# A change to a kernel

A Trainium2 kernel in Tile. Each change is traced through the code before it is run; then its result is given, and at the end why.

## The inputs

From the reference program:

~~~python
D_MODEL = 1024
BATCH = 1
SEQ = 256
DEPTH = 1
GRID_W = 64
DA_HEADS = 4
DA_HEAD_DIM = 64
DA_V_DIM = 2 * DA_HEAD_DIM
DA_WIDTH = DA_HEADS * DA_V_DIM
Q_BLOCK = 128
ROPE_THETA = 10000.0
NA_HEADS = 8
NA_HEAD_DIM = 64
NA_WIDTH = NA_HEADS * NA_HEAD_DIM
NA_KH_MAX = 8
NA_KW = 16
N_BRANCHES = 2
IN_COLS = 3 * DA_WIDTH + 3 * NA_WIDTH + N_BRANCHES * D_MODEL
IN_SPLITS = (DA_WIDTH, 2 * DA_WIDTH, 3 * DA_WIDTH,
             3 * DA_WIDTH + NA_WIDTH, 3 * DA_WIDTH + 2 * NA_WIDTH,
             3 * DA_WIDTH + 3 * NA_WIDTH)
N_EXPERTS = 32
TOP_K = 4
D_EXPERT = 1024
SWIGLU_ALPHA = 1.702
SWIGLU_LIMIT = 7.0
MOE_BLOCK = 256
LN_EPS = 1e-5
RMS_EPS = 1e-5
DEEPNORM_ALPHA = (2 * DEPTH) ** 0.25
DEEPNORM_BETA = (8 * DEPTH) ** -0.25
kernel_name = "hybrid_diffattn_natten_moe_deepnorm"
_drawn_inputs = setup_inputs
def setup_inputs(seed: int = 0) -> dict:
    key = jax.random.key(seed)
    ks = jax.random.split(key, 24)
    L = DEPTH
    f32 = jnp.float32
    def nrm(k, shape, s):
        return jax.random.normal(k, shape, f32) * s
    col_scale = jnp.concatenate([
        jnp.ones((2 * DA_WIDTH,), f32), jnp.full((DA_WIDTH,), DEEPNORM_BETA, f32),
        jnp.ones((2 * NA_WIDTH,), f32), jnp.full((NA_WIDTH,), DEEPNORM_BETA, f32),
        jnp.ones((N_BRANCHES * D_MODEL,), f32)])
    return {
        "x": nrm(ks[0], (BATCH, SEQ, D_MODEL), 1.0),
        "w_in": nrm(ks[1], (L, D_MODEL, IN_COLS), D_MODEL ** -0.5) * col_scale,
        "b_in": nrm(ks[2], (L, IN_COLS), 0.02),
        "lambda_q1": nrm(ks[3], (L, DA_HEAD_DIM), 0.1),
        "lambda_k1": nrm(ks[4], (L, DA_HEAD_DIM), 0.1),
        "lambda_q2": nrm(ks[5], (L, DA_HEAD_DIM), 0.1),
        "lambda_k2": nrm(ks[6], (L, DA_HEAD_DIM), 0.1),
        "subln_g": 1.0 + nrm(ks[7], (L, DA_V_DIM), 0.02),
        "rpb": nrm(ks[8], (L, NA_HEADS, 2 * NA_KH_MAX - 1, 2 * NA_KW - 1), 0.02),
        "w_branch_da": nrm(ks[9], (L, DA_WIDTH, D_MODEL), DA_WIDTH ** -0.5),
        "w_branch_na": nrm(ks[10], (L, NA_WIDTH, D_MODEL), NA_WIDTH ** -0.5),
        "w_out": nrm(ks[11], (L, D_MODEL, D_MODEL), D_MODEL ** -0.5) * DEEPNORM_BETA,
        "ln1_g": 1.0 + nrm(ks[12], (L, D_MODEL), 0.02),
        "ln1_b": nrm(ks[13], (L, D_MODEL), 0.02),
        "w_router": nrm(ks[14], (L, D_MODEL, N_EXPERTS), D_MODEL ** -0.5),
        "b_router": nrm(ks[15], (L, N_EXPERTS), 0.01),
        "w_mlp1": nrm(ks[16], (L, N_EXPERTS, D_MODEL, 2 * D_EXPERT), D_MODEL ** -0.5),
        "b_mlp1": nrm(ks[17], (L, N_EXPERTS, 2 * D_EXPERT), 0.02),
        "w_mlp2": nrm(ks[18], (L, N_EXPERTS, D_EXPERT, D_MODEL), D_EXPERT ** -0.5) * DEEPNORM_BETA,
        "b_mlp2": nrm(ks[19], (L, N_EXPERTS, D_MODEL), 0.02),
        "ln2_g": 1.0 + nrm(ks[20], (L, D_MODEL), 0.02),
        "ln2_b": nrm(ks[21], (L, D_MODEL), 0.02),
    }
def setup_inputs(seed=0):
    import zlib
    import numpy as np
    out = dict(_drawn_inputs(seed))
    spreads = {}
    factors = {'lambda_q1': 4.462,
     'lambda_k1': 3.372,
     'lambda_q2': 47.733,
     'subln_g': 4.156,
     'rpb': 48.772,
     'b_router': 3.014,
     'b_mlp1': 8.0,
     'b_mlp2': 6.504,
     'ln2_g': 8.718,
     'ln2_b': 8.107}
    for name, (base, spread) in spreads.items():
        noise = np.random.default_rng([zlib.crc32(name.encode()), seed]).standard_normal(out[name].shape)
        drawn = base * np.exp(spread * noise) if base else spread * noise
        out[name] = __import__('jax').numpy.asarray(drawn.astype(out[name].dtype))
    for name, factor in factors.items():
        out[name] = (out[name] * factor).astype(out[name].dtype)
    return out
~~~

## The kernel

This version passes the check below. Parts that the changes do not touch are left out, as marked.

~~~python
import math
from contextlib import ExitStack
import concourse.bass as bass
import concourse.tile as tile
from concourse import mybir
from concourse._compat import with_exitstack
from concourse.masks import make_identity
F32 = mybir.dt.float32
F32R = mybir.dt.float32r
I32 = mybir.dt.int32
AF = mybir.ActivationFunctionType
ALU = mybir.AluOpType
AX = mybir.AxisListType
T = 256
D = 1024
NE = 32
CAP = 64
RING = 5
SPL = 2
ALPHA = 2.0 ** 0.25
LN_EPS = 1e-5
LAM_INIT = 0.8 - 0.6 * math.exp(-0.3 * 0)
LIMIT = 7.0
SIG = 1.702
NEG = -1.0e30
@with_exitstack
def block_kernel(ctx: ExitStack, tc: tile.TileContext, x, xT, w_in, cols_in, b_v, lam_v,
# ... lines 28 to 30 left out
    keep = ctx.enter_context(tc.tile_pool(name="keep", bufs=1))
    ringp = ctx.enter_context(tc.tile_pool(name="ring", bufs=RING))
    splp = ctx.enter_context(tc.tile_pool(name="spl", bufs=SPL))
    big = ctx.enter_context(tc.tile_pool(name="big", bufs=1))
    pp = ctx.enter_context(tc.tile_pool(name="pp", bufs=1, space=bass.MemoryType.PSUM))
    def act(o, i, f=AF.Copy, **kw):
        return nc.scalar.activation(o, i, f, **kw)
    def tt(o, a, b, op):
        return nc.vector.tensor_tensor(out=o, in0=a, in1=b, op=op)
    def bc(src, parts=128):
        n = src.shape[-1]
        return bass.AP(tensor=src.tensor, offset=src.offset, ap=[[0, parts], [1, n]])
# ... lines 43 to 53 left out
    def m1c(e, u):
        return w1[e, u * 256:(u + 1) * 256, :].rearrange("(p r) c -> p r c", p=128)
    def m2c(e, u):
        return w2[e, u * 512:(u + 1) * 512, :].rearrange("(p k) c -> p k c", p=128)
# ... lines 58 to 64 left out
    ring = {}
    home = {}
    def spl_tile():
        return splp.tile([128, 4096], F32, name="ring2", tag="sp")
    def ring_tile():
        return ringp.tile([128, 4096], F32, name="ring")
    def feed(where=ring_tile):
# ... lines 72 to 78 left out
        if 2 * u < N1:
            for i in (2 * u, 2 * u + 1):
# ... lines 81 to 87 left out
                elif i < 3:
                    for j in range(2):
                        nc.sync.dma_start(v[:, 2 * j:2 * j + 2], src[:, 2 * j:2 * j + 2])
                        if i == 1:
                            load_x(2 + j)
                else:
                    nc.sync.dma_start(v, src)
            return
        kind, e, c = expert_unit(u)
        if kind == "m1":
            nc.sync.dma_start(t.rearrange("p (r c) -> p r c", r=2), m1c(e, c // 2))
        else:
            v, src = t.rearrange("p (k c) -> p k c", k=4), m2c(e, c // 2)
            cuts = (0, 4) if e < NE - 1 else (0, 2, 4) if c == 0 else (0, 2, 3, 4)
            for a, b in zip(cuts, cuts[1:]):
                nc.sync.dma_start(v[:, a:b], src[:, a:b])
    def expert_unit(u):
        return seq[2 * u - N1]
    half = [N1 // 2]
    queue.remove(N1 // 2)
    lnt = []
    def feed_half(s):
        if s == 0 and N1 // 2 in home:
            half[0] = queue.pop(0) if queue else None
        u = half[0]
        if u is None:
            return
        home[u] = "half"
        kind, e, c = expert_unit(u)
        t = ring[2 * u + s] = big.tile([128, 2048], F32, name="ring5", tag=("nh", "xl")[s])
# ... lines 118 to 121 left out
    def refill(i):
        where = home[i // 2]
        if where == "half" and len(queue) < 64:
            if i % 2 == 0:
                load_ln2(big.tile([128, 2, D], F32, name="ln2", tag="nh"))
            else:
                lnt.append(big.tile([128, 2, D], F32, name="fin", tag="xl"))
        elif where == "half":
            feed_half(i % 2)
        elif i % 2:
            feed(where)
    parts = {}
    def split_tile():
        t = splp.tile([128, 2, 2, 1024], F32R, name="sp", tag="sp")
        return [[t[:, u, n] for n in range(2)] for u in range(2)]
    def split(i, also=lambda q: None):
        if i < N1 and (i, 0) not in parts:
            t = split_tile()
            for u in range(2):
                s = ring[i][:, u * 1024:(u + 1) * 1024]
                ws = t[u]
                act(ws[0], s)
                tt(ws[1], s, ws[0].bitcast(F32), ALU.subtract)
                also(2 + u)
                k = chunks[i][1] // 2
                parts[i, u] = [w.rearrange("p (k c) -> p k c", k=k) for w in ws]
    def wsplit(i):
        k = chunks[i][1] // 2
        p = [parts.pop((i, u)) for u in range(2)]
        return [lambda r, cols=slice(None), n=n: p[r // k][n][:, r % k, cols] for n in range(2)]
    ident = keep.tile([128, 128], F32, name="ident")
    lstrict = keep.tile([128, 128], F32, name="lstrict")
    ones = keep.tile([128, 128], F32, name="ones")
    eps = keep.tile([128, 1], F32, name="eps")
    warm = keep.tile([128, 1], F32, name="warm")
    maskM = keep.tile([128, 2, NE], F32, name="maskM")
    gates = keep.tile([128, 2, NE], F32, name="gates")
    posm = keep.tile([128, 2, NE], F32, name="posm")
    most = keep.tile([1, 1], I32, name="most")
    wr = keep.tile([128, 8, NE], F32, name="wr")
    br = keep.tile([2, 2, NE], F32, name="br")
    brs = keep.tile([128, 2, NE], F32, name="brs")
    gbx = keep.tile([128, 2, 8], F32, name="gbx")
# ... lines 165 to 170 left out
    def preload(f, after):
        act(warm[0:1], after, f, scale=0.0, bias=eps[0:1])
    after = {}
    def at(key, f, *a):
        after.setdefault(key, []).append((f, a))
    def run_after(key):
        for f, a in after.pop(key, ()):
            f(*a)
    p1_scope = ctx.enter_context(ExitStack())
    p1 = p1_scope.enter_context(tc.tile_pool(name="p1", bufs=1))
    xTt = big.tile([128, 8, T], F32, name="xTt", tag="an")
    col = keep.tile([128, 57], F32, name="col")
    binT, gcol, g1col, b1col = col[:, 0:40], col[:, 40:41], col[:, 41:49], col[:, 49:57]
    cst = p1.tile([128, 2 * T + 64], F32, name="cst")
    cs = cst[:, 0:2 * T].rearrange("p (a t) -> p a t", a=2)
    msk = cst[:, 2 * T:]
    lamt = p1.tile([128, 4, 64], F32, name="lamt")
    def load_x(q):
        nc.sync.dma_start(xTt[:, 2 * q:2 * q + 2],
                          xT[256 * q:256 * q + 256, :].rearrange("(k p) t -> p k t", p=128))
    p = pp.tile([128, 512], F32, name="tp", bufs=1)
# ... lines 192 to 200 left out
    XH = big.tile([128, 8, T], F32R, name="XH", tag="xh")
    XL = big.tile([128, 8, T], F32R, name="XL", tag="xl")
    def split_x(q):
        s = slice(2 * q, 2 * q + 2)
        act(XH[:, s], xTt[:, s])
        tt(XL[:, s], xTt[:, s], XH[:, s].bitcast(F32), ALU.subtract)
# ... lines 207 to 215 left out
    nlam = p1.tile([128, 1], F32, name="nlam")
    bvd = p1.tile([128, 4], F32, name="bvd")
    lt = p1.tile([128, 2, 64], F32, name="lt")
    ls = p1.tile([128, 2], F32, name="ls")
    def neg_lam():
        tt(lt[:, 0], lamt[:, 0], lamt[:, 1], ALU.mult)
        tt(lt[:, 1], lamt[:, 2], lamt[:, 3], ALU.mult)
        nc.vector.tensor_reduce(out=ls, in_=lt, axis=AX.X, op=ALU.add)
        act(ls, ls, AF.Exp)
        tt(nlam, ls[:, 1:2], ls[:, 0:1], ALU.subtract)
        nc.vector.tensor_scalar(nlam, nlam, -LAM_INIT, None, op0=ALU.add)
        nc.vector.tensor_scalar(gcol, gcol, 1.0 - LAM_INIT, None, op0=ALU.mult)
        nc.vector.scalar_tensor_tensor(out=bvd, in0=binT[:, 8:12], scalar=nlam, in1=binT[:, 8:12],
                                       op0=ALU.mult, op1=ALU.add)
    qq = big.tile([128, 2, 8, T], F32, name="qq", tag="qq")
    qk_da, qk_na = qq[:, 0], qq[:, 1]
    vv = big.tile([128, 2, 2, 512], F32, name="vv", tag="v")
    vt = [vv[:, j] for j in range(2)]
    pj = {}
    def proj_t(i):
        g, s = divmod(i, 2)
        wh, wl = wsplit(i)
        if s == 0:
            pj[g] = pp.tile([128, 4, T], F32, name="pj", bufs=2)
# ... lines 240 to 247 left out
    def proj_v(i):
        g, s = divmod(i, 2)
        wh, wl = wsplit(i)
        if s == 0:
            pj[g] = pp.tile([128, 2, 512], F32, name="pj", bufs=2)
# ... lines 253 to 260 left out
    def evac_t(g, dst, f=AF.Identity):
        for c in range(4):
            act(dst[:, c], pj[g][:, c], f, bias=binT[:, 4 * g + c:4 * g + c + 1])
    def rope(dst, g):
        cb = cs[:, 0:1].to_broadcast([128, 2, T])
        for u in range(2):
            qb = p1.tile([128, 2, T], F32, name="qb", tag="pr", bufs=2)
# ... lines 268 to 270 left out
            tm = p1.tile([128, 2, T], F32, name="tm", tag="w", bufs=2)
# ... lines 272 to 278 left out
    def evac_v(g, j):
        act(vt[j], pj[g])
    SC, W, WT = {}, {}, {}
    aTsq = big.tile([128, 2, 4, T], F32, name="aTsq", tag="nh")
    aT, sq = aTsq[:, 0], aTsq[:, 1]
    PV = {}
    def da_scores(h):
        for c in range(2):
            SC[h, c] = pp.tile([128, 2, T], F32, name="sc", bufs=2)
        for q in range(2):
            for c in range(2):
                cc = slice(c * 64, (c + 1) * 64)
                nc.tensor.matmul(SC[h, c][:, q], lhsT=qk_da[cc, h, q * 128:(q + 1) * 128],
                                 rhs=qk_da[cc, 4 + h, :], start=True, stop=True)
    def da_softmax(h):
        pr = {}
        sms = {}
        for c in range(2):
            sc = SC.pop((h, c))
            sm = sms[c] = p1.tile([128, 4, 2], F32, name="sm", bufs=4)
            nc.vector.tensor_reduce(out=sm[:, 0], in_=sc, axis=AX.X, op=ALU.max)
            nc.vector.tensor_scalar(sm[:, 1], sm[:, 0], -0.125, None, op0=ALU.mult)
            pr[c] = p1.tile([128, 2, T], F32, name="pr", bufs=2)
# ... lines 302 to 305 left out
        W[h] = p1.tile([128, 2, T], F32, name="w", bufs=2)
# ... lines 307 to 311 left out
    def w_transpose(key):
        w = W.pop(key)
        tp = pp.tile([128, 2, T], F32, name="tp", bufs=1)
        for q in range(2):
            for k in range(2):
                nc.tensor.transpose(tp[:, k, q * 128:(q + 1) * 128], w[:, q, k * 128:(k + 1) * 128], ident)
        WT[key] = p1.tile([128, 2, T], F32, name="wt", bufs=2)
        act(WT[key], tp)
    def da_pv(h):
        wt = WT.pop(h)
        pv = pp.tile([128, T], F32, name="pv", bufs=1)
        for k in range(2):
            nc.tensor.matmul(pv, lhsT=vt[0][:, k, h * 128:(h + 1) * 128], rhs=wt[:, k],
                             start=(k == 0), stop=(k == 1))
        act(aT[:, h], pv, AF.Identity, bias=bvd[:, h:h + 1])
        act(sq[:, h], aT[:, h], AF.Square)
    AA = big.tile([128, 2, 4, T], F32R, name="AA", tag="an")
    AH, AL = AA[:, 0], AA[:, 1]
    def da_norm(u):
        hh = slice(2 * u, 2 * u + 2)
        ms = pp.tile([128, 2, T], F32, name=("tp", "pv")[u], bufs=1)
        nc.tensor.matmul(ms, lhsT=ones, rhs=sq[:, hh], start=True, stop=True)
        rs = p1.tile([128, 2, T], F32, name="tm", tag="w", bufs=2)
        act(rs, ms, AF.Sqrt, scale=1.0 / 128.0, bias=eps)
        nc.vector.reciprocal(out=rs, in_=rs)
        nc.vector.scalar_tensor_tensor(out=rs, in0=aT[:, hh], scalar=gcol, in1=rs,
                                       op0=ALU.mult, op1=ALU.mult)
        act(AH[:, hh], rs)
        tt(AL[:, hh], rs, AH[:, hh].bitcast(F32), ALU.subtract)
    NB = {}
    def na_bias(h):
        NB[h] = p1.tile([128, 2, T], F32, name="nb", bufs=3)
        nc.sync.dma_start(NB[h], rpbx[h].rearrange("(q p) k -> p q k", p=128))
        v = NB[h].rearrange("p q (r c) -> p (q r) c", c=64)
        nc.gpsimd.tensor_tensor(out=v, in0=v, in1=msk[:, None, :].to_broadcast([128, 8, 64]), op=ALU.add)
    def na_scores(p):
        for s in range(2):
            SC["n", 2 * p + s] = pp.tile([128, 2, T], F32, name="sc", bufs=2)
        for q in range(2):
            for s in range(2):
                rr = slice(s * 64, s * 64 + 64)
                nc.tensor.matmul(SC["n", 2 * p + s][:, q], lhsT=qk_na[rr, p, q * 128:(q + 1) * 128],
                                 rhs=qk_na[rr, 4 + p, :], start=True, stop=True)
    def na_softmax(h):
        sc = SC.pop(("n", h))
        nb = NB.pop(h)
        s = p1.tile([128, 2, T], F32, name="pr", bufs=2)
        nc.vector.scalar_tensor_tensor(out=s, in0=sc, scalar=0.125, in1=nb, op0=ALU.mult, op1=ALU.add)
        sm = p1.tile([128, 4, 2], F32, name="sm", bufs=4)
        nc.vector.tensor_reduce(out=sm[:, 0], in_=s, axis=AX.X, op=ALU.max)
        nc.vector.tensor_scalar(sm[:, 1], sm[:, 0], -1.0, None, op0=ALU.mult)
        if h == 7:
            late["zero"] = keep.tile([128, 1], F32, name="zero")
            nc.vector.tensor_scalar(late["zero"], sm[:, 1, 1:2], 0.0, None, op0=ALU.mult)
        w = p1.tile([128, 2, T], F32, name="w", bufs=2)
# ... lines 367 to 372 left out
    NN = []
    def na_alloc():
        n = big.tile([128, 2, 4, T], F32R, name="NN", tag="nh")
        NN.extend((n[:, 0], n[:, 1]))
    def na_pv(p):
        wt = [WT.pop(("n", 2 * p + s)) for s in range(2)]
        pv = pp.tile([128, T], F32, name="pv", bufs=1)
        for k in range(2):
            for s in range(2):
                h = 2 * p + s
                nc.tensor.matmul(pv[s * 64:s * 64 + 64], lhsT=vt[1][:, k, h * 64:(h + 1) * 64], rhs=wt[s][:, k],
                                 start=(k == 0), stop=(k == 1), skip_group_check=True)
        b = binT[:, 20 + p:21 + p]
        act(NN[0][:, p], pv, AF.Identity, bias=b)
        nc.vector.scalar_tensor_tensor(out=NN[1][:, p], in0=pv, scalar=b, in1=NN[0][:, p].bitcast(F32),
                                       op0=ALU.add, op1=ALU.subtract)
    G = {}
    YB = {}
    MT = {}
    def gate_alloc(n):
        G[n] = qq[:, "ab".index(n)]
    def gate(n, g, half, f):
        evac_t(g, G[n][:, 4 * half:4 * half + 4], f)
    def branch(i):
# ... lines 397 to 399 left out
        y = pp.tile([128, 4, T], F32, name="pj", bufs=2)
# ... lines 401 to 408 left out
    def gate_a(half):
        y = YB[half, 0]
        for u in range(2):
            g = slice(4 * half + 2 * u, 4 * half + 2 * u + 2)
            tt(G["a"][:, g], G["a"][:, g], y[:, 2 * u:2 * u + 2], ALU.mult)
    def merge(half):
        y = YB[half, 1]
        if half == 0:
            MT["h"] = big.tile([128, 8, T], F32R, name="MH", tag="xh")
            MT["l"] = big.tile([128, 8, T], F32R, name="ML", tag="xl")
        gb = G["b"]
        for u in range(2):
            g = slice(4 * half + 2 * u, 4 * half + 2 * u + 2)
            tt(gb[:, g], gb[:, g], y[:, 2 * u:2 * u + 2], ALU.mult)
            tt(gb[:, g], gb[:, g], G["a"][:, g], ALU.add)
            act(MT["h"][:, g], gb[:, g])
            tt(MT["l"][:, g], gb[:, g], MT["h"][:, g].bitcast(F32), ALU.subtract)
    OUT = {}
    def outproj(steps):
        ws = {s: wsplit(24 + s) for s in steps}
        if 0 in steps:
            for t in range(2):
                for h in range(2):
                    nm = ("sc", "sc", "tp", "pv")[2 * t + h]
                    OUT[t, h] = pp.tile([128, 512], F32, name=nm, bufs=2 if nm == "sc" else 1)
# ... lines 434 to 446 left out
    def late_loads():
        late["x"] = big.tile([128, 2, D], F32, name="xres", tag="an")
        nc.sync.dma_start(late["x"], x.rearrange("(q p) d -> p q d", p=128))
    def router_loads():
        nc.sync.dma_start(wr, w_router.rearrange("(k p) e -> p k e", p=128))
        nc.sync.dma_start(br[0:1, 0], b_router.rearrange("(o e) -> o e", o=1))
        for j, src in enumerate((ln1_g, ln1_b)):
            nc.sync.dma_start(gbx[:, j].rearrange("p (c r) -> p c r", r=2), src.rearrange("(c p r) -> p c r", p=128, r=2))
    def router_fold():
        p = pp.tile([128, 512], F32, name="tp", bufs=1)
# ... lines 457 to 459 left out
        p = pp.tile([128, 512], F32, name="tp", bufs=1)
# ... lines 461 to 505 left out
    for i in range(N1):
# ... lines 507 to 524 left out
        if i == 18:
            p1_scope.close()
            p2 = ctx.enter_context(tc.tile_pool(name="p2", bufs=1))
            p2b = ctx.enter_context(tc.tile_pool(name="p2b", bufs=1))
            last = ctx.enter_context(tc.tile_pool(name="last", bufs=1))
            feed(lambda: last.tile([128, 4096], F32, name="ring4"))
        if i == 23:
            feed_half(0)
            feed(lambda: big.tile([128, 4096], F32, name="ring3", tag="qq"))
    slot = p2.tile([128, CAP], F32, name="slot")
    slotp = p2.tile([128, 1], F32, name="slotp")
    stack = p2.tile([128, NE], F32R, name="stack")
# ... lines 537 to 546 left out
    st = [keep.tile([128, 2, 6], F32, name="bnst", bufs=2) for t in range(2)]
    mv = [keep.tile([128, 4], F32, name="bnmv", bufs=2) for t in range(2)]
    def cut(h):
        return slice(h * 512, (h + 1) * 512)
    def residual(t, h):
        v = xn[:, t, cut(h)]
        nc.vector.scalar_tensor_tensor(out=v, in0=v, scalar=ALPHA, in1=OUT[t, h], op0=ALU.mult, op1=ALU.add)
        nc.vector.bn_stats(out=st[t][:, h, :], in_=v)
    def moments(t):
        m = mv[t]
        nc.vector.bn_aggr(out=m[:, 0:2], in_=st[t])
        act(m[:, 2:3], m[:, 1:2], AF.Sqrt, bias=eps)
    def inverse(t):
        m = mv[t]
        nc.vector.reciprocal(out=m[:, 3:4], in_=m[:, 2:3])
        if t == 1:
            nc.vector.scalar_tensor_tensor(out=m[:, 2:3], in0=m[:, 0:1], scalar=-1.0, in1=m[:, 3:4],
                                           op0=ALU.mult, op1=ALU.mult)
    def normal(t):
        m = mv[t]
        for c in (slice(0, 512), slice(512, 1024)) if t == 0 else (slice(0, 256), slice(256, 512), slice(512, 1024)):
            v = xn[:, t, c]
            if t == 0:
                nc.vector.tensor_scalar(v, v, m[:, 0:1], m[:, 3:4], op0=ALU.subtract, op1=ALU.mult)
            else:
                act(v, v, AF.Identity, scale=m[:, 3:4], bias=m[:, 2:3])
    xT_, lsT, lgs = {}, {}, {}
    def turn(t, h):
        pt = pp.tile([128, 4, 128], F32, name="sc", bufs=2)
        for k in range(4):
            nc.tensor.transpose(pt[:, k], xn[:, t, (4 * h + k) * 128:(4 * h + k + 1) * 128], ident)
        xT_[t, h] = p2b.tile([128, 4, 128], F32, name="x1T", tag=("gl", "oh", "ol")[t * (1 + h)], bufs=2 - t)
        act(xT_[t, h], pt)
    def part(t, h):
        for k in range(4):
            nc.tensor.matmul(Y[t][k * NE:(k + 1) * NE, 0, 0:128], lhsT=wr[:, 4 * h + k], rhs=xT_[t, h][:, k],
                             start=(h == 0), stop=(h == 1), skip_group_check=True)
    def part_out(t):
        lsT[t] = p2b.tile([128, 128], F32, name="lsT", tag="as", bufs=2)
        if t == 0:
            nc.vector.tensor_copy(lsT[t], Y[t][:, 0, 0:128])
        else:
            act(lsT[t], Y[t][:, 0, 0:128])
    def total(t):
        nc.tensor.matmul(Y[t][:, 1, 0:NE], lhsT=lsT[t], rhs=stack.bitcast(F32), start=True, stop=True)
    def logits(t):
        lg = lgs[t] = keep.tile([128, NE], F32, name="lg", bufs=2)
        nc.vector.scalar_tensor_tensor(out=lg, in0=brs[:, 1], scalar=mv[t][:, 0:1], in1=Y[t][:, 1, 0:NE],
                                       op0=ALU.mult, op1=ALU.add)
        nc.vector.scalar_tensor_tensor(out=lg, in0=lg, scalar=mv[t][:, 3:4], in1=brs[:, 0],
                                       op0=ALU.mult, op1=ALU.add)
    def keep_clock(n):
        p = pp.tile([128, 512], F32, name="sc", bufs=2)
        nc.tensor.matmul(p[:, 0:n], lhsT=ones, rhs=ones[:, 0:1].to_broadcast([128, n]), start=True, stop=True)
    m8s = {}
    def choose(t):
        pl = lgs[t]
        m8 = m8s[t] = keep.tile([128, 8], F32, name="m8", bufs=2)
        nc.vector.max(out=m8, in_=pl)
        lr = keep.tile([128, NE], F32, name="lr", bufs=2)
        top = keep.tile([128, 8], F32, name="top", bufs=2)
        nc.vector.memset(top[:, 4:8], -3.0e38)
        nc.vector.tensor_copy(top[:, 0:4], m8[:, 0:4])
        nc.vector.match_replace(out=lr, in_to_replace=top, in_values=pl, imm_value=-3.4e38)
        tt(maskM[:, t], lr, pl, ALU.not_equal)
    def keep_logits(t):
        nm = keep.tile([128, 2], F32, name="nm", bufs=2)
        nc.vector.tensor_scalar(nm[:, 0:1], m8s[t][:, 0:1], -1.0, None, op0=ALU.mult)
        lgs[t] = lgs[t], nm
    PC = {}
    def count(t):
        PC[t] = Y[t][:, 1, 64:64 + NE]
        nc.tensor.matmul(PC[t], lhsT=lstrict, rhs=maskM[:, t], start=(t == 0), stop=True)
    def count_first():
        nc.tensor.matmul(Y[1][:, 1, 64:64 + NE], lhsT=ones, rhs=maskM[:, 0], start=True, stop=False)
    def place(t):
        nc.vector.scalar_tensor_tensor(out=posm[:, t], in0=PC[t], scalar=1.0, in1=maskM[:, t],
                                       op0=ALU.add, op1=ALU.mult)
    def softmax_gates():
        for t in range(2):
            lg, nm = lgs[t]
            ex = keep.tile([128, NE], F32, name="ex", bufs=2)
# ... lines 629 to 635 left out
        pn = pp.tile([128, 512], F32, name="pv", bufs=1)
        for t in range(2):
            nc.tensor.matmul(pn[0:1, 0:NE], lhsT=ones[:, 0:1], rhs=maskM[:, t], start=(t == 0), stop=(t == 1))
        cmax = keep.tile([1, 1], F32, name="cmax")
        nc.vector.tensor_reduce(out=cmax, in_=pn[0:1, 0:NE], axis=AX.X, op=ALU.max)
        nc.vector.tensor_copy(most, cmax)
    P, XS, HP, HS, OP, AS, GT, GS = {}, {}, {}, {}, {}, {}, {}, {}
    xs = []
    def gather_alloc(g):
        if not xs:
            xs.append(big.tile([128, 2, 8, 2, CAP], F32, name="XS", tag="xh"))
        P[g] = p2.tile([128, 2, 2, CAP], F32, name="P", tag="P", bufs=1)
        XS[g] = xs[0][:, g % 2]
    def pick(g, ts=slice(0, 2)):
        v = posm[:, ts, 2 * g:2 * g + 2].rearrange("p t (e o) -> p t e o", o=1)
        n = slot.rearrange("p (o u c) -> p o u c", o=1, u=1)
        shape = [128, v.shape[1], 2, CAP]
        return tt(P[g][:, ts], n.to_broadcast(shape), v.to_broadcast(shape), ALU.is_equal)
    def gather(g, k0, split=False):
        if not split:
            px = pp.tile([128, 2, 2, CAP], F32, name="pv" if k0 % 4 else "tp", bufs=1)
            px = [px[:, 0], px[:, 1]]
        else:
            px = [pp.tile([128, 2, CAP], F32, name=n, bufs=1) for n in ("pv", "tp")]
# ... lines 660 to 667 left out
    rows = p2.tile([128, 512], F32R, name="rows")
    def token_rows():
        z = p2b.tile([128, 2, 3, NE], F32, name="z", tag="gl", bufs=2)
        hi = z[:, :, 0].bitcast(F32R)
        nc.vector.tensor_copy(hi, gates)
        tt(z[:, :, 1], gates, z[:, :, 0], ALU.subtract)
        nc.vector.tensor_copy(z[:, :, 2], posm)
        nc.vector.memset(rows[0:64, 256:512].bitcast(F32), 0.0)
        nc.vector.memset(rows[64:96, 0:256].bitcast(F32), 0.0)
        return z
    def token_rows_turn(z):
        p = pp.tile([128, 2, 128], F32, name="pv", bufs=1)
        for t in range(2):
            nc.tensor.transpose(p[0:96, t], z[:, t].rearrange("p a e -> p (a e)"), ident)
        v = p.rearrange("p t n -> p (t n)")
        act(rows[0:64, 0:256], v[0:64])
        act(rows[64:96, 256:512], v[64:96])
    def onehot(e):
        p = pp.tile([128, 512], F32, name="pv", bufs=1)
        nc.tensor.matmul(p, lhsT=stack[0:96, e:e + 1].to_broadcast([96, 128]), rhs=rows[0:96], start=True, stop=True)
        GT[e] = p2b.tile([128, 256], F32R, name="GT", bufs=2)
        nc.vector.tensor_scalar(GT[e], p[:, 256:512], slotp[:, 0:1], None, op0=ALU.is_equal)
        GS[e] = keep.tile([128, 1], F32, name="GS", bufs=3)
        w = p2b.tile([128, 4 * CAP], F32, name="as", bufs=2)
        nc.vector.scalar_tensor_tensor(out=w, in0=GT[e].bitcast(F32), scalar=1.0, in1=p[:, 0:256], op0=ALU.mult,
                                       op1=ALU.mult, accum_out=GS[e])
    bT = []
    def bias_load():
        bT.append(big.tile([64, 1024], F32, name="b1r", tag="v"))
        nc.gpsimd.dma_start(bT[0], b1.rearrange("e (h n) -> (e h) n", h=2))
        bT.append(p2.tile([128, 2, 8, NE], F32, name="bT", bufs=1))
    def bias_turn(s):
        v = bT[0].rearrange("r (p j k s) -> r s k j p", j=2, k=2, s=2)
        p = pp.tile([128, 2, 2, NE, 2], F32, name="sc", bufs=2)
        for k in range(2):
            for j in range(2):
                nc.tensor.transpose(p[:, k, j].rearrange("p e h -> p (e h)"), v[:, s, k, j], ident[:64, :64])
        v = p.rearrange("p k j e h -> p (k j) e h")
        for h in range(2):
            act(bT[1][:, h, 4 * s:4 * s + 4], v[:, :, :, h])
    hsas = []
    def m1(i, e, c):
        if c == 0:
            for h in range(2):
                HP[h] = pp.tile([128, 512], F32, name="sc", bufs=2)
# ... lines 713 to 718 left out
        if c == 7:
            if not hsas:
                hsas.append(big.tile([128, 4, 512], F32, name="hsas", tag="v"))
# ... lines 722 to 724 left out
    def activate(e):
        AS[e] = hsas[0][:, 2 + e % 2].rearrange("p (a k c) -> p a k c", a=4, k=2)
        w = []
        for h in range(2):
            v = HS[e][:, h].rearrange("q (p k s) -> q s k p", k=2, s=2)
            nm = "sc" if e else ("tp", "pv")[h]
            p = pp.tile([128, 2, 2, 128], F32, name=nm, bufs=2 if e else 1)
# ... lines 732 to 734 left out
            gl = p2b.tile([128, 2, 4 * CAP], F32, name="gl", bufs=2)
# ... lines 736 to 739 left out
            s = p2b.tile([128, 4 * CAP], F32, name="as", bufs=2)
            nc.vector.tensor_scalar(g, g, LIMIT, None, op0=ALU.min)
            act(s, g, AF.Sigmoid, scale=SIG)
            nc.vector.tensor_scalar(l, l, -LIMIT, LIMIT, op0=ALU.max, op1=ALU.min)
            w.append((g, l, s))
        for h in range(2):
            g, l, s = w[h]
            nc.vector.scalar_tensor_tensor(out=g, in0=l, scalar=1.0, in1=g, op0=ALU.add, op1=ALU.mult)
            a = AS[e][:, 2 * h:2 * h + 2].rearrange("p j k c -> p k j c")
            tt(a, g.rearrange("p (k j c) -> p k j c", k=2, j=2), s.rearrange("p (k j c) -> p k j c", k=2, j=2),
               ALU.mult)
        if e == NE - 1:
            preload(AF.Sqrt, s[0:1, 0:1])
    def m2(i, e, c):
        if c == 0:
            OP[e] = pp.tile([128, 512], F32, name="tp" if e < NE - 1 else "pv", bufs=1)
        for k in range(2):
            for j in range(2):
                n = k * 1024 + j * 512
                nc.tensor.matmul(OP[e][j * CAP:(j + 1) * CAP], lhsT=AS[e][:, c, k], rhs=ring[i][:, n:n + 512],
                                 start=(c + k == 0), stop=(c == 3 and k == 1), skip_group_check=True)
        refill(i)
        if c == 3:
            gate_o(e)
    OHL = {}
    def gate_o(e):
        oh = p2b.tile([128, 512], F32R, name="oh", bufs=1)
        ol = p2b.tile([128, 512], F32R, name="ol", bufs=1)
        n = 512 if e < NE - 1 else 256
        for c in range(0, 512, n):
            s = slice(c, c + n)
            act(oh[:, s], OP[e][:, s], scale=GS[e])
            nc.vector.scalar_tensor_tensor(out=ol[:, s], in0=OP[e][:, s], scalar=GS[e], in1=oh[:, s].bitcast(F32),
                                           op0=ALU.mult, op1=ALU.subtract)
        OHL[e] = oh, ol
    def combine(e):
        for n, t in ((0, 0), (0, 1), (1, 0), (1, 1)) if e < NE - 1 else ((0, 0), (1, 0), (0, 1), (1, 1)):
            w = OHL[e][n]
            for j in range(2):
                r = slice(j * CAP, (j + 1) * CAP)
                nc.tensor.matmul(Y[t][:, j], lhsT=GT[e][r, t * 128:(t + 1) * 128], rhs=w[r], start=(e + n == 0),
                                 stop=False, skip_group_check=True)
    x1p = []
    def x1_part(t, h, j):
        gb = p2b.tile([128, 4, 128], F32, name="gb", tag="oh", bufs=1)
        for k in range(4):
            act(gb[:, k], ident, scale=(g1col, b1col)[j][:, 4 * h + k:4 * h + k + 1])
        p = pp.tile([128, 512], F32, name="pv", bufs=1)
        nc.tensor.matmul(p, lhsT=ones, rhs=gb.rearrange("p k c -> p (k c)"), start=True, stop=True)
        if j == 0:
            x1p[:] = [p2b.tile([128, 512], F32, name="x1p", tag="ol", bufs=1)]
        v = x1p[0]
        tt(v, v if j else xn[:, t, cut(h)], p, ALU.add if j else ALU.mult)
    def y_x1(t, h):
        nc.tensor.matmul(Y[t][:, h], lhsT=lstrict, rhs=x1p[0], start=False, stop=False, skip_group_check=True)
    yb = []
    def y_bias_load():
        for h in range(2):
            yb.append(p2b.tile([64, 512], F32, name="b2t", tag="gl", bufs=2))
            for j in range(2):
                nc.gpsimd.dma_start(yb[h][j * NE:(j + 1) * NE], b2[:, cut(h)])
    def y_bias(h):
        bh = p2b.tile([64, 512], F32R, name="bh", tag="oh", bufs=1)
        bl = p2b.tile([64, 512], F32R, name="bl", tag="ol", bufs=1)
        act(bh, yb[h])
        tt(bl, yb[h], bh.bitcast(F32), ALU.subtract)
        for t in range(2):
            for w in bh, bl:
                nc.tensor.matmul(Y[t][:, h], lhsT=rows[0:64, t * 128:(t + 1) * 128], rhs=w, start=False, stop=False,
                                 skip_group_check=True)
    def load_ln2(t):
        lnt.append(t)
        for j, src in enumerate((ln2_g, ln2_b)):
            nc.gpsimd.dma_start(lnt[0][0:1, j], bc(src, 1))
    def spread_ln2(j, h):
        p = pp.tile([128, 512], F32, name="pv", bufs=1)
        nc.tensor.matmul(p, lhsT=ones[0:1], rhs=lnt[0][0:1, j, cut(h)], start=True, stop=True)
        act(lnt[0][:, j, cut(h)], p)
    def row_stats(t, hs=(0, 1)):
        for h in hs:
            nc.vector.bn_stats(out=st[t][:, h, :], in_=Y[t][:, h])
    for e in range(NE):
        if e:
            at(("m1", e, 2), onehot, e)
            at(("m2", e - 1, 0), activate, e)
        at(("m1", e + 2, 1) if e + 2 < NE else ("m2", e + 1, 1) if e + 1 < NE else ("m2", e, 3), combine, e)
        g = e // 2 + 1
        if g < NE // 2:
            if e % 2 == 0:
                at(("m1", e, 4), gather_alloc, g)
                at(("m1", e, 4), pick, g)
            for k in ((0, 2), (4, 6))[e % 2] if e > 1 else ((0,), (2, 4, 6))[e]:
                at(("m1", e, 5 if e else 7), gather, g, k)
    n_most = []
    def count_load():
        n_most.append(nc.values_load(most[0:1, 0:1], min_val=0, max_val=T))
    at(("m1", 8, 0), count_load)
    late_z = []
    def gates_late():
        preload(AF.Exp, mv[1][0:1, 2:3])
        softmax_gates()
        late_z.append(token_rows())
    at(("m1", 0, 2), gates_late)
    at(("m1", 0, 4), lambda: token_rows_turn(late_z[0]))
    at(("m1", 1, 1), lambda: nc.gpsimd.tensor_scalar(lstrict, ident, ALPHA, None, op0=ALU.mult))
    for e in range(4):
        t, h = divmod(e, 2)
        at(("m1", 9 + e, 2), x1_part, t, h, 0)
        at(("m1", 9 + e, 4), x1_part, t, h, 1)
        at(("m1", 9 + e, 6), y_x1, t, h)
    at(("m1", 1, 3), onehot, 0)
    at(("m1", 1, 1), activate, 0)
    at(("m1", 8, 3), y_bias_load)
    at(("m1", 8, 4), y_bias, 0)
    at(("m1", 8, 6), y_bias, 1)
    for j, key in enumerate(("m2", e, 1) for e in range(NE - 8, NE - 4)):
        at(key, spread_ln2, j // 2, j % 2)
    at(("m2", NE - 1, 3), row_stats, 0)
    Y = [pp.tile([128, 2, 512], F32, name="pj", bufs=2) for t in range(2)]
# ... lines 859 to 861 left out
    moments(0)
    inverse(0)
    residual(1, 0)
    turn(0, 0)
# ... lines 866 to 913 left out
    def rest(e, cols):
        for j in range(2):
            pos = p2b.tile([128, 128], F32, name="rpos", tag="as", bufs=2)
            nc.gpsimd.iota(pos, pattern=[[1, 128]], base=CAP + 1 + 128 * j, channel_multiplier=0,
                           allow_small_or_imprecise_dtypes=True)
            ohg = big.tile([128, 2, 2, 128], F32, name="rohg", tag="xh")
            oh, og = ohg[:, 0], ohg[:, 1]
            for t in range(2):
                nc.vector.tensor_scalar(oh[:, t], pos, cols[:, 0, t, 0:1], None, op0=ALU.is_equal)
                nc.vector.tensor_scalar(og[:, t], pos, cols[:, 0, t, 0:1], cols[:, 1, t, 0:1],
                                        op0=ALU.is_equal, op1=ALU.mult)
            gt = p2b.tile([128, 2, 128], F32, name="rgt", tag="GT", bufs=2)
            p = pp.tile([128, 2, 128], F32, name="pv", bufs=1)
            for t in range(2):
                nc.tensor.transpose(p[:, t], og[:, t], ident)
            act(gt, p)
            xga = big.tile([128, 2, 8, 128], F32, name="rxg", tag="v")
            xg = xga[:, 0]
            for u in range(2):
                p = pp.tile([128, 4, 128], F32, name="sc", bufs=2)
                for k in range(4):
                    kk = 4 * u + k
                    for t in range(2):
                        nc.tensor.matmul(p[:, k], lhsT=xn[:, t, kk * 128:(kk + 1) * 128], rhs=oh[:, t],
                                         start=(t == 0), stop=(t == 1))
                    act(xg[:, kk], p[:, k], AF.Identity, scale=g1col[:, kk:kk + 1], bias=b1col[:, kk:kk + 1])
            aT = xga[:, 1]
            def load(src, q):
                t = ringp.tile([128, 2, 4, 512], F32, name="rw", tag="ring")
                w = [t[:, u] for u in range(2)]
                for u in range(2):
                    nc.sync.dma_start(w[u], src[bass.ds(e, 1), u * 512:(u + 1) * 512, q * 512:(q + 1) * 512]
                                      .rearrange("o (k p) c -> p (o k) c", p=128))
                return w
            for q in range(4):
                w = load(w1, q)
                p = pp.tile([128, 512], F32, name="tp", bufs=1)
                for k in range(8):
                    nc.tensor.matmul(p, lhsT=xg[:, k], rhs=w[k // 4][:, k % 4], start=(k == 0), stop=(k == 7))
                hb = p2b.tile([128, 256, 2], F32, name="rh", tag="oh", bufs=1)
                src = b1[bass.ds(e, 1), q * 512:(q + 1) * 512]
                nc.sync.dma_start(hb.rearrange("p a b -> p (a b)"), src.to_broadcast([128, 512]))
                tt(hb, hb, p.rearrange("p (a b) -> p a b", b=2), ALU.add)
                g = p2b.tile([128, 2, 256], F32, name="rg", tag="ol", bufs=1)
                nc.vector.tensor_scalar(g[:, 0], hb[:, :, 0], LIMIT, None, op0=ALU.min)
                nc.vector.tensor_scalar(hb[:, :, 1], hb[:, :, 1], -LIMIT, LIMIT, op0=ALU.max, op1=ALU.min)
                act(g[:, 1], g[:, 0], AF.Sigmoid, scale=SIG)
                nc.vector.scalar_tensor_tensor(out=g[:, 0], in0=hb[:, :, 1], scalar=1.0, in1=g[:, 0],
                                               op0=ALU.add, op1=ALU.mult)
                tt(g[:, 0], g[:, 0], g[:, 1], ALU.mult)
                p = pp.tile([128, 2, 128], F32, name="pv", bufs=1)
                for u in range(2):
                    nc.tensor.transpose(p[:, u], g[:, 0, u * 128:(u + 1) * 128], ident)
                act(aT[:, 2 * q:2 * q + 2], p)
            for h in range(2):
                w = load(w2, h)
                p = pp.tile([128, 512], F32, name="tp", bufs=1)
                for k in range(8):
                    nc.tensor.matmul(p, lhsT=aT[:, k], rhs=w[k // 4][:, k % 4], start=(k == 0), stop=(k == 7))
                o = p2b.tile([128, 512], F32, name="ro", tag="oh", bufs=1)
                act(o, p)
                for t in range(2):
                    nc.tensor.matmul(Y[t][:, h], lhsT=gt[:, t], rhs=o, start=False, stop=False, skip_group_check=True)
    lnt, fin = lnt[0], [lnt[1][:, t] for t in range(2)]
    nmr = keep.tile([128, 2], F32, name="nmr")
    def spread_of(t):
        nc.vector.bn_aggr(out=mv[t][:, 0:2], in_=st[t])
        act(mv[t][:, 2:3], mv[t][:, 1:2], AF.Sqrt, bias=eps)
    def inverse(t):
        nc.vector.reciprocal(out=mv[t][:, 3:4], in_=mv[t][:, 2:3])
        nc.vector.scalar_tensor_tensor(out=nmr[:, t:t + 1], in0=mv[t][:, 0:1], scalar=-1.0, in1=mv[t][:, 3:4],
                                       op0=ALU.mult, op1=ALU.mult)
    def piece(t, h, a=0, b=512):
        s = slice(512 * h + a, 512 * h + b)
        return fin[t][:, 512 * h + a:512 * h + b], Y[t][:, h, a:b], lnt[:, 0, s], lnt[:, 1, s], out[t * 128:(t + 1) * 128, s]
    def by_pool(*p):
        v, y, g, b, o = piece(*p)
        t = p[0]
        v = big.tile([128, b.shape[-1]], F32, name="finp", tag=("xh", "v")[t])
        act(v, y, AF.Identity, scale=mv[t][:, 3:4], bias=nmr[:, t:t + 1])
        nc.gpsimd.tensor_tensor(out=v, in0=v, in1=g, op=ALU.mult)
        nc.gpsimd.tensor_tensor(out=v, in0=v, in1=b, op=ALU.add)
        return lambda: nc.scalar.dma_start(o, v)
    def by_vector(*p, between=lambda: None):
        v, y, g, b, o = piece(*p)
        t = p[0]
        nc.vector.scalar_tensor_tensor(out=v, in0=y, scalar=mv[t][:, 0:1], in1=g, op0=ALU.subtract, op1=ALU.mult)
        between()
        nc.vector.scalar_tensor_tensor(out=v, in0=v, scalar=mv[t][:, 3:4], in1=b, op0=ALU.mult, op1=ALU.add)
        nc.sync.dma_start(o, v)
    def last_norm():
        with tc.manual_schedule():
            spread_of(0)
            row_stats(1, (0,))
            inverse(0)
            s = [by_pool(0, 0)]
            row_stats(1, (1,))
            spread_of(1)
            by_vector(0, 1, between=lambda: (inverse(1), s.append(by_pool(1, 1, 384))))
            s[0]()
            by_vector(1, 0)
            by_vector(1, 1, 0, 384)
            s[1]()
    with tc.If(n_most[0] <= CAP, preferred_fallthrough_block=True) as common:
        last_norm()
    with common.Else():
        cn = p2.tile([128, 2, 2, 2, NE + 1], F32, name="rcols", tag="P", bufs=1)
# ... lines 1021 to 1024 left out
        nc.vector.tensor_copy(cols[:, 1, :, 0:NE], gates)
        with tc.For_i(0, NE, 1) as er:
            rest(er, cols)
            nc.vector.tensor_copy(nxt[:, :, :, 0:NE], cols[:, :, :, 1:NE + 1])
            nc.vector.tensor_copy(cols, nxt)
        row_stats(0)
        last_norm()
def layouts(inp):
# ... lines 1033 to 1045 left out
    row = q[None, :] // 64 - q[:, None] // 64 + 7
# ... lines 1047 to 1066 left out
def kernel(**inputs):
# ... lines 1068 to 1072 left out
    for name, v in layouts(inputs).items():
        v = np.ascontiguousarray(v)
        arrays[f"in_{name}_dram"] = v
        args.append(nc.dram_tensor(f"in_{name}_dram", v.shape, mybir.dt.from_np(v.dtype),
                                   kind="ExternalInput").ap())
    o = nc.dram_tensor("out_0_dram", (T, D), F32, kind="ExternalOutput").ap()
# ... lines 1079 to 1083 left out
~~~

## The check

Each version is built for the chip and then run in the instruction-level simulator with its race detector on. The run must end, and the outputs must be finite and agree with the reference within bounds. A version can fail by a data race, a semaphore race, a deadlock, NaN or inf, wrong values, a read of memory that it has not written, or a refusal by the build. The simulator fills memory that was never written with NaN and refuses most reads of bytes that still belong to an earlier tile. Tile gives a tile its slot at its first write; tiles of one tag take their slots in the order in which the code first writes them, while other ready work may be reordered; a deadlock over slots is found when the kernel is built. The race detector takes semaphore waits and drains, with what follows from them, as order. Queue order serves between TensorE's matmuls and transposes, except in the row-tile case below; on another engine it does not order a compute instruction's write after an earlier compute instruction's read, whatever the distance. It also counts as data races, when nothing orders them, two engines on one PSUM bank and 32-partition quadrant, reads included; two matmuls from different row tiles of one tiling mode into one bank and quadrant; and two Pool instructions in which different Q7 cores both read or both write the same 16 partitions, the cores being counted from each operand's start partition. A wait on an engine's compute instruction covers its earlier compute instructions. Most reads of SBUF or PSUM bytes last written under another tensor's name are refused, padding included.

## Change 1, to the kernel above

~~~diff
--- before.py
+++ after.py
@@ -98,9 +98,14 @@
             nc.sync.dma_start(t.rearrange("p (r c) -> p r c", r=2), m1c(e, c // 2))
         else:
             v, src = t.rearrange("p (k c) -> p k c", k=4), m2c(e, c // 2)
-            cuts = (0, 4) if e < NE - 1 else (0, 2, 4) if c == 0 else (0, 2, 3, 4)
-            for a, b in zip(cuts, cuts[1:]):
-                nc.sync.dma_start(v[:, a:b], src[:, a:b])
+            if (e, c) == (NE - 1, 2):
+                v = t.rearrange("p (h k c) -> p h k c", h=2, k=4)
+                for h, a, b in ((0, 0, 2), (0, 2, 4), (1, 0, 2), (1, 2, 3), (1, 3, 4)):
+                    nc.sync.dma_start(v[:, h, a:b], src[:, a:b, h * 512:(h + 1) * 512])
+            else:
+                cuts = (0, 4) if e < NE - 1 else (0, 2, 4)
+                for a, b in zip(cuts, cuts[1:]):
+                    nc.sync.dma_start(v[:, a:b], src[:, a:b])
     def expert_unit(u):
         return seq[2 * u - N1]
     half = [N1 // 2]
@@ -751,8 +756,10 @@
         if e == NE - 1:
             preload(AF.Sqrt, s[0:1, 0:1])
     def m2(i, e, c):
+        if e == NE - 1:
+            return m2_last(i, c)
         if c == 0:
-            OP[e] = pp.tile([128, 512], F32, name="tp" if e < NE - 1 else "pv", bufs=1)
+            OP[e] = pp.tile([128, 512], F32, name="tp", bufs=1)
         for k in range(2):
             for j in range(2):
                 n = k * 1024 + j * 512
@@ -761,19 +768,59 @@
         refill(i)
         if c == 3:
             gate_o(e)
+    def m2_last(i, c):
+        e = NE - 1
+        if c == 0:
+            OP[e] = pp.tile([128, 512], F32, name="pv", bufs=1)
+        o = OP[e]
+        def step(row, h, w, first=False, last=False):
+            for j in range(2):
+                nc.tensor.matmul(o[j * CAP:(j + 1) * CAP, h * 256:(h + 1) * 256], lhsT=AS[e][:, row // 2, row % 2],
+                                 rhs=w[:, j * 256:(j + 1) * 256], start=first, stop=last, skip_group_check=True)
+        if c < 2:
+            for k in range(2):
+                for h in range(2):
+                    n = k * 1024 + h * 512
+                    step(2 * c + k, h, ring[i][:, n:n + 512], first=(c + k + h == 0))
+        else:
+            h = c - 2
+            for r in range(4):
+                step(4 + r, h, ring[i][:, r * 512:(r + 1) * 512], last=(r == 3))
+                if (h, r) == (1, 1):
+                    combine_last(0)
+            gate_last(h)
+    def gate_last(h):
+        e, s = NE - 1, slice(h * 256, (h + 1) * 256)
+        if h == 0:
+            oh = p2b.tile([128, 512], F32R, name="oh", bufs=1)
+            ol = p2b.tile([128, 512], F32R, name="ol", bufs=1)
+            act(oh[:, s], OP[e][:, s], scale=GS[e])
+            nc.vector.scalar_tensor_tensor(out=ol[:, s], in0=OP[e][:, s], scalar=GS[e], in1=oh[:, s].bitcast(F32),
+                                           op0=ALU.mult, op1=ALU.subtract)
+            OHL[e, h] = oh[:, s], ol[:, s]
+        else:
+            of = p2b.tile([128, 256], F32, name="of", tag="as", bufs=2)
+            act(of, OP[e][:, s], scale=GS[e])
+            OHL[e, h] = (of,)
+    def combine_last(h):
+        e = NE - 1
+        for t in range(2):
+            for w in OHL[e, h]:
+                for j in range(2):
+                    r = slice(j * CAP, (j + 1) * CAP)
+                    g = GT[e][r, t * 128:(t + 1) * 128]
+                    nc.tensor.matmul(Y[t][:, h, j * 256:(j + 1) * 256], lhsT=g if h == 0 else g.bitcast(F32), rhs=w[r],
+                                     start=False, stop=False, skip_group_check=True)
     OHL = {}
     def gate_o(e):
         oh = p2b.tile([128, 512], F32R, name="oh", bufs=1)
         ol = p2b.tile([128, 512], F32R, name="ol", bufs=1)
-        n = 512 if e < NE - 1 else 256
-        for c in range(0, 512, n):
-            s = slice(c, c + n)
-            act(oh[:, s], OP[e][:, s], scale=GS[e])
-            nc.vector.scalar_tensor_tensor(out=ol[:, s], in0=OP[e][:, s], scalar=GS[e], in1=oh[:, s].bitcast(F32),
-                                           op0=ALU.mult, op1=ALU.subtract)
+        act(oh, OP[e], scale=GS[e])
+        nc.vector.scalar_tensor_tensor(out=ol, in0=OP[e], scalar=GS[e], in1=oh.bitcast(F32), op0=ALU.mult,
+                                       op1=ALU.subtract)
         OHL[e] = oh, ol
     def combine(e):
-        for n, t in ((0, 0), (0, 1), (1, 0), (1, 1)) if e < NE - 1 else ((0, 0), (1, 0), (0, 1), (1, 1)):
+        for n, t in ((0, 0), (0, 1), (1, 0), (1, 1)):
             w = OHL[e][n]
             for j in range(2):
                 r = slice(j * CAP, (j + 1) * CAP)
@@ -818,11 +865,26 @@
     def row_stats(t, hs=(0, 1)):
         for h in hs:
             nc.vector.bn_stats(out=st[t][:, h, :], in_=Y[t][:, h])
+    Z = {}
+    def z_offset(t):
+        Z[t] = pp.tile([128, 512], F32, name="sc", bufs=2)
+        nc.tensor.matmul(Z[t], lhsT=ones[0:1], rhs=lnt[0][0:1, 1, cut(0)], start=True, stop=False,
+                         skip_group_check=True)
+    def last_parts():
+        for t in range(2):
+            row_stats(t, (0,))
+        combine_last(1)
+        for t in range(2):
+            tt(lnt[1][:, t, cut(0)], Y[t][:, 0], lnt[0][:, 0, cut(0)], ALU.mult)
+        pk = pp.tile([128, 512], F32, name="tp", bufs=1)
+        for j in range(2):
+            nc.tensor.matmul(pk[:, 0:256], lhsT=ones, rhs=ones[:, 0:1].to_broadcast([128, 256]), start=True, stop=True)
     for e in range(NE):
         if e:
             at(("m1", e, 2), onehot, e)
             at(("m2", e - 1, 0), activate, e)
-        at(("m1", e + 2, 1) if e + 2 < NE else ("m2", e + 1, 1) if e + 1 < NE else ("m2", e, 3), combine, e)
+        if e < NE - 1:
+            at(("m1", e + 2, 1) if e + 2 < NE else ("m2", e + 1, 0), combine, e)
         g = e // 2 + 1
         if g < NE // 2:
             if e % 2 == 0:
@@ -854,7 +916,9 @@
     at(("m1", 8, 6), y_bias, 1)
     for j, key in enumerate(("m2", e, 1) for e in range(NE - 8, NE - 4)):
         at(key, spread_ln2, j // 2, j % 2)
-    at(("m2", NE - 1, 3), row_stats, 0)
+    for t in range(2):
+        at(("m2", NE - 2, 1 + t), z_offset, t)
+    at(("m2", NE - 1, 3), last_parts)
     Y = [pp.tile([128, 2, 512], F32, name="pj", bufs=2) for t in range(2)]
     bias_load()
     residual(0, 0)
@@ -930,7 +994,7 @@
             xga = big.tile([128, 2, 8, 128], F32, name="rxg", tag="v")
             xg = xga[:, 0]
             for u in range(2):
-                p = pp.tile([128, 4, 128], F32, name="sc", bufs=2)
+                p = pp.tile([128, 4, 128], F32, name="tp", bufs=1)
                 for k in range(4):
                     kk = 4 * u + k
                     for t in range(2):
@@ -1014,8 +1078,38 @@
             by_vector(1, 0)
             by_vector(1, 1, 0, 384)
             s[1]()
+    nr = {}
+    def turn_mean(t):
+        p = pp.tile([128, 512], F32, name="tp", bufs=1)
+        nc.tensor.matmul(p[0:1, 0:128], lhsT=nmr[:, t:t + 1], rhs=ident, start=True, stop=True)
+        nr[t] = p2b.tile([1, 128], F32, name="nr", tag="gl", bufs=2)
+        act(nr[t], p[0:1, 0:128])
+    def z_mean(t, stop=True):
+        nc.tensor.matmul(Z[t], lhsT=nr[t], rhs=lnt[0:1, 0, cut(0)], start=False, stop=stop, skip_group_check=True)
+    def common_norm():
+        with tc.manual_schedule():
+            row_stats(0, (1,))
+            spread_of(0)
+            row_stats(1, (1,))
+            inverse(0)
+            dg = p2b.tile([128, 128], F32, name="dg", tag="as", bufs=2)
+            act(dg, ident, scale=mv[0][:, 3:4])
+            turn_mean(0)
+            spread_of(1)
+            nc.tensor.matmul(Z[0], lhsT=dg, rhs=fin[0][:, cut(0)], start=False, stop=False, skip_group_check=True)
+            z_mean(0)
+            by_vector(0, 1, between=lambda: inverse(1))
+            turn_mean(1)
+            z_mean(1)
+            v = big.tile([128, 512], F32, name="finp", tag="xh")
+            act(v, Z[0])
+            nc.scalar.dma_start(out[0:128, cut(0)], v)
+            by_vector(1, 1)
+            v = fin[1][:, cut(0)]
+            nc.vector.scalar_tensor_tensor(out=v, in0=v, scalar=mv[1][:, 3:4], in1=Z[1], op0=ALU.mult, op1=ALU.add)
+            nc.sync.dma_start(out[128:256, cut(0)], v)
     with tc.If(n_most[0] <= CAP, preferred_fallthrough_block=True) as common:
-        last_norm()
+        common_norm()
     with common.Else():
         cn = p2.tile([128, 2, 2, 2, NE + 1], F32, name="rcols", tag="P", bufs=1)
         cols, nxt = cn[:, 0], cn[:, 1]
~~~

### Trace

1. Hunks in order.
- - `feed`: the last w2 unit is loaded as `p h k c`, five DMAs; the other w2 unit of expert 31 uses cuts (0, 2, 4).
- `m2`: expert 31 goes to `m2_last`; the others use tag "tp".
- New `m2_last`, `gate_last`, `combine_last`: bank "pv", tags "oh", "ol", "as", banks `Y[t][:, h]`.
- `gate_o` and `combine`: the special cases for expert 31 are removed.
- New `z_offset` (two "sc" tiles) and `last_parts` (`st`, `lnt[1]`, one "tp" tile).
- Schedule: `combine(30)` moves to ("m2", 31, 0), `combine(31)` is removed, `z_offset` runs at ("m2", 30, 1) and ("m2", 30, 2), `last_parts` replaces `row_stats(0)`.
- `rest`: the gather tile moves from "sc" to "tp".
- `common_norm` replaces `last_norm` in the `If` branch: "tp", "gl", "as", "xh", `Z`.

2. Layout of the last unit. `src` is [128, 4, 1024] and `v` is [128, 2, 4, 512]. If the second half of the tile is `ring[i]` for c = 3, as the unit shape implies, c = 2 holds columns 0..511 of rows 4..7 and c = 3 holds columns 512..1023. The cuts cover k = 0..3 for both h. In the old code c = 2 used `AS[e][:, 2, k]` with unit rows 0, 1, and c = 3 used `AS[e][:, 3, k]` with rows 2, 3. The new `row = 4 + r` gives `AS[:, 2, 0]` at r = 0, `AS[:, 2, 1]` at r = 1, `AS[:, 3, 1]` at r = 3, which matches. Some of the lines that decide whether this unit goes through `feed` or `feed_half` are left out.

3. Output layout of `m2_last`. `o[j*64:(j+1)*64, h*256:(h+1)*256]` holds model columns `h*512 + j*256` onward. `combine_last` writes `Y[t][:, h, j*256:(j+1)*256]` from rows `r`, the same columns.

4. Accumulation flags in the "pv" bank. Does h = 1 start correctly with `start=False`? At c = k = h = 0 both j carry `first`: j = 0 covers partitions 0..63, j = 1 covers 64..127. The Trainium skill, "PSUM — Partial Sum Buffer", states that a first matmul clears the written-bits of the whole bank on the quadrants it writes, and that a later matmul overwrites where the bit is clear. So j = 1 leaves the bits of j = 0 alone. The first h = 1 matmul finds columns 256..511 clear and overwrites. Rows 1..7 add. The sums are right.

5. `gate_last(0)` reads `OP[:, 0:256]` on ScalarE and VectorE while c = 3 writes columns 256..511 of the same bank. It is one tile, and Tile serializes two engines on one bank of a tile, so the c = 3 matmuls wait for both reads.

6. Row tiles in `combine_last`. The loop `for j in range(2)` takes `r = slice(j*64, (j+1)*64)`, `lhsT=GT[e][r, ...]` and `rhs=w[r]`. For j = 0 both operands start at partition 0, for j = 1 at partition 64, with K = 64 and M = 128. The Trainium skill, "TensorE: Matmul & The Clock Gate", states that the row position follows the operands' start partition and that matmuls in distinct row groups run concurrently. These two are therefore different row tiles of one tiling mode.

7. Which banks do they write? `Y[t]` is [128, 2, 512] fp32, 2048 bytes for each h, one bank each. The old `combine` writes `Y[t][:, j]`: row tile 0 goes to the first bank and row tile 1 to the second. The new code at h = 0, t = 0, w = `oh` writes `Y[0][:, 0, 0:256]` for j = 0 (bytes 0..1023) and `Y[0][:, 0, 256:512]` for j = 1 (bytes 1024..2047). Both lie in one bank, on all four quadrants. The sequence continues with `ol` j = 0, j = 1 into that bank, then four more into `Y[1][:, 0]`. At h = 1 the last pair is `Y[1][:, 1, 0:256]` and `Y[1][:, 1, 256:512]`, again one bank.

8. Is anything between j = 0 and j = 1? They are consecutive TensorE instructions. Their inputs `GT[31]`, `oh` and `ol` are each written whole over 128 partitions by instructions that precede both, so j = 1 has no producer that waits for j = 0. Tile gives two TensorE instructions queue order only, and the check does not accept queue order across row tiles. The columns are disjoint, but the PSUM page cited in step 4 states that the collision goes by bank and quadrant, and that different row tiles must be kept apart by software. This is an unordered pair, met at `combine_last(0)`, at (h, r) = (1, 1), on every input, before the `If`.

9. Slots "oh" and "ol", one each. `gate_o(30)` writes them at ("m2", 30, 3). `combine(30)` reads them at ("m2", 31, 0). `gate_last(0)` takes new tiles at c = 2, after those readers are issued on TensorE. No cycle forms.

10. Slots "sc", two. `activate(31)` runs at ("m2", 30, 0) and takes both; `Z[0]` and `Z[1]` follow at c = 1 and c = 2 and stay live into the `If`. Does any later code need "sc"? `m1` takes it at c = 0; the key ("m2", e + 1, 0) for e = 30 against ("m1", e + 2, 1) otherwise suggests that m1 of expert 31 precedes m2 of expert 30, though `seq` is left out. `rest` now uses "tp". The old `last_norm` takes no PSUM tile. On the printed lines no third "sc" tile follows.

11. `z_offset` reads `lnt[0][0:1, 1, cut(0)]`. `spread_ln2(1, 0)` writes it at ("m2", 26, 1), under the same tile. K = 1 with `start=True` fills all 128 partitions and 512 columns of `Z[t]`. `z_mean` is also K = 1 at partition 0, the same row tile. The `dg` matmul uses the full array, a different tiling mode, which the check's rule does not pair with them.

12. `last_parts`. `row_stats(t, (0,))` follows `combine_last(0)`, so half 0 is complete. `tt` has one PSUM input, which is legal. It needs `lnt[1]`, appended by `refill`; `m2_last` never calls `refill`, so the append has to come from an earlier chunk, and those lines are left out. `pk` is written twice with `start=True` and never read.

13. Values in `common_norm`. `Z[0]` = b + rstd·(Y·g) + (−mean·rstd)·g, the layer norm. For t = 1, `v·rstd + Z[1]` gives the same, with `Z[1]` = b + nmr·g. `turn_mean` writes `p[0:1, 0:128]` and reads only that. `inverse(t)` writes `nmr[:, t]` before `turn_mean(t)`. `dg` takes an "as" slot; `of` holds one, released after `combine_last(1)`. The four output pieces cover `out`.

14. `rest` on "tp" with one slot: matmuls into `p[:, k]` and reads by `act` alternate in one bank of one tile and are serialized. In `Else`, `row_stats(0)` and `last_norm` recompute all of `st` and rewrite `fin`.

15. Weighing. The open points are in unseen lines: the order of `seq`, the source of `lnt[1]`, and the route of the last unit. None shows a fault in the printed code. The pair in steps 6 to 8 is certain on every schedule and independent of data. The forecast is a data race, a PSUM bank conflict between row tiles 0 and 64 in `Y[0][:, 0]`, first at `combine_last(0)`.

Verdict before the run: it fails with a data race (chance of passing: 8 in 100).

### Result

The version failed with a data race.

~~~text
PsumBankConflict: PSUM bank conflict (core 0): PE WRITE(pj_2056) and the earlier PE WRITE(pj_2056) both use PSUM bank 1, partitions 0-31, and nothing orders them: the earlier instruction is PE instruction #3698 and engine PE is only synchronized with PE instructions through #3693. PSUM collision: two Tensor Engine matmuls from different row tiles (stationary operands at SBUF partitions 0 and 64, tiling mode 64x128) write the same PSUM bank quadrant (partitions 0-127 and 0-127) without ordering. The PE array runs different row tiles of one tiling mode concurrently; on trn2 this is NRT error 1004 (PSUM_COLLISION) at 4 or more fp32 columns per matmul and silently wrong sums at 1-2 columns.
Prior Instruction I-6358 :  PE Matmult out=[dt.float32@pj_2056_set:[[1024, 128], [1, 256]]] in=[dt.float32r@oh_6350_set:[[512, 64], [1, 256]], dt.float32r@GT_6238_set:[[256, 64], [1, 128]]] start_tensor_calc=False stop_tensor_calc=False tile_size=(64, 128) tile_position=(0, 0) 
Current Instruction I-6359 :  PE Matmult out=[dt.float32@pj_2056_set+256:[[1024, 128], [1, 256]]] in=[dt.float32r@oh_6350_set+32768:[[512, 64], [1, 256]], dt.float32r@GT_6238_set+16384:[[256, 64], [1, 128]]] start_tensor_calc=False stop_tensor_calc=False tile_size=(64, 128) tile_position=(64, 0) 
~~~

## Trying a fix

Steps 6 to 8 found it. PE instructions I-6358 and I-6359 are the `j` pair of `combine_last(0)`: `tile_position` (0, 0) and (64, 0), both into `pj_2056`, the second at +256. Each bank `Y[t][:, h]` needs one row tile, so column half `h` must occupy partitions `h * CAP` onward of `OP[31]`.

~~~diff
--- before.py
+++ after.py
@@ -775,12 +775,11 @@
         o = OP[e]
         def step(row, h, w, first=False, last=False):
-            for j in range(2):
-                nc.tensor.matmul(o[j * CAP:(j + 1) * CAP, h * 256:(h + 1) * 256], lhsT=AS[e][:, row // 2, row % 2],
-                                 rhs=w[:, j * 256:(j + 1) * 256], start=first, stop=last, skip_group_check=True)
+            nc.tensor.matmul(o[h * CAP:(h + 1) * CAP], lhsT=AS[e][:, row // 2, row % 2],
+                             rhs=w, start=first, stop=last, skip_group_check=True)
         if c < 2:
             for k in range(2):
                 for h in range(2):
                     n = k * 1024 + h * 512
-                    step(2 * c + k, h, ring[i][:, n:n + 512], first=(c + k + h == 0))
+                    step(2 * c + k, h, ring[i][:, n:n + 512], first=(c + k == 0))
         else:
             h = c - 2
@@ -791,15 +790,15 @@
             gate_last(h)
     def gate_last(h):
-        e, s = NE - 1, slice(h * 256, (h + 1) * 256)
+        e, r = NE - 1, slice(h * CAP, (h + 1) * CAP)
         if h == 0:
             oh = p2b.tile([128, 512], F32R, name="oh", bufs=1)
             ol = p2b.tile([128, 512], F32R, name="ol", bufs=1)
-            act(oh[:, s], OP[e][:, s], scale=GS[e])
-            nc.vector.scalar_tensor_tensor(out=ol[:, s], in0=OP[e][:, s], scalar=GS[e], in1=oh[:, s].bitcast(F32),
+            act(oh[r], OP[e][r], scale=GS[e][r])
+            nc.vector.scalar_tensor_tensor(out=ol[r], in0=OP[e][r], scalar=GS[e][r], in1=oh[r].bitcast(F32),
                                            op0=ALU.mult, op1=ALU.subtract)
-            OHL[e, h] = oh[:, s], ol[:, s]
+            OHL[e, h] = oh, ol
         else:
-            of = p2b.tile([128, 256], F32, name="of", tag="as", bufs=2)
-            act(of, OP[e][:, s], scale=GS[e])
+            of = p2b.tile([128, 512], F32, name="of", tag="gl", bufs=2)
+            act(of[r], OP[e][r], scale=GS[e][r])
             OHL[e, h] = (of,)
     def combine_last(h):
@@ -807,9 +806,8 @@
         for t in range(2):
             for w in OHL[e, h]:
-                for j in range(2):
-                    r = slice(j * CAP, (j + 1) * CAP)
-                    g = GT[e][r, t * 128:(t + 1) * 128]
-                    nc.tensor.matmul(Y[t][:, h, j * 256:(j + 1) * 256], lhsT=g if h == 0 else g.bitcast(F32), rhs=w[r],
-                                     start=False, stop=False, skip_group_check=True)
+                r = slice(h * CAP, (h + 1) * CAP)
+                g = GT[e][r, t * 128:(t + 1) * 128]
+                nc.tensor.matmul(Y[t][:, h], lhsT=g if h == 0 else g.bitcast(F32), rhs=w[r],
+                                 start=False, stop=False, skip_group_check=True)
     OHL = {}
     def gate_o(e):
~~~

Row tile 0 now writes only `Y[t][:, 0]` and row tile 64 only `Y[t][:, 1]`, as in `combine`. Each half opens its own two quadrants with `start=True`. `of` grows to 512 columns, which a "gl" slot already holds, so no space is added; it is released before `nr` needs two slots. What remains is a fault hidden so far in `common_norm` or `last_parts`, where slots or the order of left-out lines could fail. Chance of passing: 80 in 100.

The patched version passed the check.

The run confirms that the pair is gone and that no second fault showed; it was not run on a chip. The patch cures the fault. In `m2_last` it gives up the `j` pair of column tiles: for c < 2 the `h` pair takes its place, and at c = 2 and c = 3 each step is a single matmul on one column tile.

"needs one row tile" and "must occupy partitions" are stricter than the rule: a wait between the two row tiles would also do, and so would another layout, such as operands over all 128 rows with zeros in the blocks that must not add. "Row tile 0 now writes only `Y[t][:, 0]`": true in `combine_last`, but `y_bias` also writes `Y[t][:, 1]` from rows 0 to 63.

## Why change 1 failed

The rule, from the message and the Trainium skill, "PSUM — Partial Sum Buffer": matmuls from different row tiles of one tiling mode must not write one bank and quadrant unordered. The matmul of `combine`, which the change leaves as it was, is protected by `Y[t][:, j]`, one bank per row tile.

A chip would be harmed: both sources give the collision error at 4 or more fp32 columns, and the failing matmuls write more than that (not run on a chip).

The trace in hindsight. Steps 6 to 8 decided it.

Step 8: "each written whole" is false for `oh` and `ol`; `gate_last(0)` writes only columns 0..255 of 512, on all 128 partitions, so the conclusion stands.

Step 14: "rewrite `fin`" is false in part; `by_pool` writes `finp`, leaving columns 0..511 of `fin[0]` and 896..1023 of `fin[1]` as they were.

Steps 2, 10 and 12 rested on left-out lines. The failing version built, which settles the doubts over "sc" slots and the existence of `lnt[1]`. The patched version passed with the unit layout of step 2. The values of step 13 are borne out if the run took the `If` branch, which the result does not say. The trace named no second fault, and none showed.

To carry over. When a change moves the outputs of matmuls whose operands start at different partitions (here 0 and 64, K = 64), work out the PSUM bank of each output. Unless a wait or an explicit drain orders them, different row tiles of one tiling mode collide even in disjoint columns of one bank and quadrant, and TensorE queue order does not separate them.
